# A change to a kernel

A Trainium2 kernel in raw Bass. Each change is traced through the code before it is run; then its result is given, and at the end why.

## The inputs

From the reference program:

~~~python
D_MODEL = 1024
BATCH = 1
SEQ = 256
DEPTH = 2
D_MIX = D_MODEL
CONV_CH = D_MIX // 4
CONV_WIDTH = 31
MLA_HEADS = 6
MLA_NOPE = 64
MLA_ROPE = 32
MLA_V = 64
MLA_Q_RANK = 256
MLA_KV_RANK = 128
DIFF_HEADS = 6
DIFF_HD = 32
DIFF_V = 2 * DIFF_HD
IN_COLS = 2 * CONV_CH + MLA_Q_RANK + MLA_KV_RANK + MLA_ROPE + 3 * DIFF_HEADS * DIFF_V
D_FF = 2816
N_EXPERTS = 8
TOP_K = 2
N_DENSE = (DEPTH + 1) // 2
N_MOE = DEPTH // 2
Q_BLOCK = 128
ROPE_THETA = 10000.0
RMS_EPS = 1e-6
LN_EPS = 1e-5
kernel_name = 'hybrid_conv_mla_diffattn_moe'
_drawn_inputs = setup_inputs
def setup_inputs(seed: int = 0) -> dict:
    key = jax.random.key(seed)
    ks = list(jax.random.split(key, 32))
    def nrm(shape, scale):
        return scale * jax.random.normal(ks.pop(), shape, jnp.float32)
    def gain(shape):
        return 1.0 + nrm(shape, 0.02)
    D, C, L = D_MODEL, CONV_CH, DEPTH
    return {
        'x': nrm((BATCH, SEQ, D), 1.0),
        'attn_norm': gain((L, D)),
        'w_in': nrm((L, D, IN_COLS), D ** -0.5),
        'b_glu': nrm((L, 2 * C), 0.02),
        'w_dw': nrm((L, CONV_WIDTH, C), CONV_WIDTH ** -0.5),
        'b_dw': nrm((L, C), 0.02),
        'conv_ln_g': gain((L, C)),
        'conv_ln_b': nrm((L, C), 0.02),
        'w_pw': nrm((L, C, C), C ** -0.5),
        'b_pw': nrm((L, C), 0.02),
        'q_norm': gain((L, MLA_Q_RANK)),
        'w_uq': nrm((L, MLA_Q_RANK, MLA_HEADS * (MLA_NOPE + MLA_ROPE)), MLA_Q_RANK ** -0.5),
        'kv_norm': gain((L, MLA_KV_RANK)),
        'w_ukv': nrm((L, MLA_KV_RANK, MLA_HEADS * (MLA_NOPE + MLA_V)), MLA_KV_RANK ** -0.5),
        'lambda_q1': nrm((L, DIFF_HD), 0.1),
        'lambda_k1': nrm((L, DIFF_HD), 0.1),
        'lambda_q2': nrm((L, DIFF_HD), 0.1),
        'lambda_k2': nrm((L, DIFF_HD), 0.1),
        'diff_subln': gain((L, DIFF_V)),
        'w_out': nrm((L, D_MIX, D), D_MIX ** -0.5),
        'ffn_norm': gain((L, D)),
        'w_gate_dense': nrm((N_DENSE, D, D_FF), D ** -0.5),
        'w_up_dense': nrm((N_DENSE, D, D_FF), D ** -0.5),
        'w_down_dense': nrm((N_DENSE, D_FF, D), D_FF ** -0.5),
        'w_router': nrm((N_MOE, D, N_EXPERTS), D ** -0.5),
        'w_gate_exp': nrm((N_MOE, N_EXPERTS, D, D_FF), D ** -0.5),
        'w_up_exp': nrm((N_MOE, N_EXPERTS, D, D_FF), D ** -0.5),
        'w_down_exp': nrm((N_MOE, N_EXPERTS, D_FF, D), D_FF ** -0.5),
        'final_norm': gain((D,)),
    }
def setup_inputs(seed=0):
    import zlib
    import numpy as np
    out = dict(_drawn_inputs(seed))
    spreads = {}
    factors = {'b_glu': 3.384,
     'conv_ln_g': 3.262,
     'conv_ln_b': 9.226,
     'q_norm': 8.0,
     'kv_norm': 7.732,
     'final_norm': 26.765,
     'b_pw': 6.217,
     'diff_subln': 4.838,
     'ffn_norm': 3.218}
    for name, (base, spread) in spreads.items():
        noise = np.random.default_rng([zlib.crc32(name.encode()), seed]).standard_normal(out[name].shape)
        drawn = base * np.exp(spread * noise) if base else spread * noise
        out[name] = __import__('jax').numpy.asarray(drawn.astype(out[name].dtype))
    for name, factor in factors.items():
        out[name] = (out[name] * factor).astype(out[name].dtype)
    return out
~~~

## The kernel

This version passes the check below. Parts that the changes do not touch are left out, as marked.

~~~python
import math
from contextlib import ExitStack
import numpy as np
import concourse.bass as bass
from concourse import mybir
ALU = mybir.AluOpType
ACT = mybir.ActivationFunctionType
AX = mybir.AxisListType
F32 = mybir.dt.float32
F32R = mybir.dt.float32r
I32 = mybir.dt.int32
U32 = mybir.dt.uint32
P = 128
D = 1024
T = 256
TT = T // P
KT = D // P
LAYERS = 2
CONV = 256
TAPS = 31
NOPE, ROPE, MV = 64, 32, 64
QR, KR = 256, 128
HEADS = 6
# ... lines 24 to 36 left out
IN_PIECES = [(0, 256), (256, 256), (C_CQ, 256), (C_CKV, KR + ROPE), (C_DQ, 256), (C_DQ + 256, 256),
             (C_DQ + 512, 256), (C_DV, 192), (C_DV + 192, 192)]
NIN = len(IN_PIECES)
# ... lines 40 to 45 left out
NA = 2 * (NIN + NOUT) + NFF
ITEMS_MAX = NE + 3
LAYER_PIECE0 = [0, NIN + NOUT + NFF]
# ... lines 49 to 55 left out
ROPE_AT = {6: (0, 1), 7: (2,)}
KEYS_AT = {7: (0, 1, 2)}
DVE_MID_STEPS = 15
# ... lines 59 to 71 stand in the diff
RV_GAP, RV_CHOSEN = 5, 13
GU0 = 2 * NCH
XU0 = 12
CR = 3 * HEADS
SETUP_V = 5 + 2 * LAYERS + HEADS
# ... lines 77 to 98 left out
V_ATTN, V_BGLU, V_BDW, V_LNG, V_LNB, V_BPW, V_QN, V_KVN, V_FFN, V_SUB, V_END = 0, 16, 24, 28, 32, 36, 40, 44, 46, 62, 64
K_ID = 0
# ... lines 101 to 111 left out
def tables():
# ... lines 113 to 126 left out
    dist = np.concatenate([q - np.arange(P)[None], q + P - np.arange(T)[None]], 1)
# ... lines 128 to 137 left out
def build(nc, a, out):
    with ExitStack() as ctx:
# ... lines 140 to 142 left out
        def sem(name):
            return ctx.enter_context(nc.semaphore(name))
        bank = [ctx.enter_context(nc.psum_tensor(f"bank{i}", [P, 512], F32)) for i in range(8)]
# ... lines 146 to 154 left out
        vecs = sb("vecs", [P, V_END])
# ... lines 156 to 174 left out
        bias = sb("bias", [P, HEADS, 3 * P])
        vec_rows = sb("vec_rows", [V_END, P])
        dw_rows = sb("dw_rows", [LAYERS * TAPS, CONV])
        dw = sb("dw", [P, 2, LAYERS * TAPS])
# ... lines 179 to 200 left out
        u_pad = sb("u_pad", [P, 2, TAPS - 1 + T])
        cv = sb("cv", [P, 2, 2, T])
# ... lines 203 to 256 left out
        sel_hi = hT_hi[:, 0:4, :].rearrange("p a b -> p (a b)").rearrange("p (k s) -> p k s", k=KT)
        sel_lo = hT_lo[:, 0:4, :].rearrange("p a b -> p (a b)").rearrange("p (k s) -> p k s", k=KT)
        y_hi = hT_hi[:, 4:8, :].rearrange("p a b -> p (a b)")
# ... lines 260 to 266 stand in the diff
        ident = consts[:, K_ID:K_ID + P]
        upper = consts[:, K_U:K_U + P]
        iota = consts[:, K_IOTA:K_IOTA + P]
        rotate = consts[0:QD, K_R:K_R + QD]
# ... lines 271 to 276 stand in the diff
        early_in = sem("early_in")
        taps_in = sem("taps_in")
        params_in = sem("params_in")
# ... lines 280 to 288 left out
        setup_v = sem("setup_v")
# ... lines 290 to 297 left out
        proj_evac = sem("proj_evac")
# ... lines 299 to 301 left out
        conv_step = sem("conv_step")
        sigmoid = sem("sigmoid")
        conv_act = sem("conv_act")
# ... lines 305 to 316 left out
        o_ss_mm = sem("o_ss_mm")
        o_ln = sem("o_ln")
        o_rs_done = sem("o_rs_done")
# ... lines 320 to 325 stand in the diff
        acc_part = sem("acc_part")
        x_upd = sem("x_upd")
        sg_done = sem("sg_done")
# ... lines 329 to 471 left out
        def _(pool):
# ... lines 473 to 476 left out
            def zeros():
                nc.gpsimd.memset(u_pad[:, :, 0:TAPS - 1], 0.0).then_inc(const_set, 1)
# ... lines 479 to 494 left out
            for l in range(LAYERS):
# ... lines 496 to 501 left out
                pool.wait_ge(conv_step, CS * l + CS_U - 1)
                for w in range(POOL_TAPS):
                    win = u_pad[:, 1, w:w + T]
                    wc = dw[:, 1, TAPS * l + w:TAPS * l + w + 1]
# ... lines 506 to 508 left out
                    else:
                        pool.wait_ge(pool_taps, POOL_TAPS * l + w)
                        nc.gpsimd.tensor_scalar(tap, win, wc, None, ALU.mult).then_inc(tap_done, 1)
                        pool.wait_ge(tap_done, (POOL_TAPS - 1) * l + w)
# ... lines 513 to 551 left out
        def _(act):
            A = nc.scalar.activation
            def split(n):
# ... lines 555 to 559 left out
                A(hi_of(n)[:, 0:w], t[:, 0:w], ACT.Copy).then_inc(hi_ready, 1)
            def split_expert(i, j):
# ... lines 562 to 564 left out
                A(hi_of(NA + j), t, ACT.Copy).then_inc(hi_ready, 1)
# ... lines 566 to 572 left out
            def norm_evac(j, g0):
                for k in range(KT):
                    if k % 2 == 0:
                        act.wait_ge(hT_mm, 4 * j + k // 2 + 1)
                    A(hT_hi[:, k, :], bank[k // 2][:, (k % 2) * T:(k % 2 + 1) * T], ACT.Copy,
                      scale=vecs[:, g0 + k:g0 + k + 1]).then_inc(hThi_done, 1)
# ... lines 579 to 584 left out
            A(vecs[:], bank[4][:, 0:V_END], ACT.Copy).then_inc(setup_a, 1)
            act.wait_ge(setup_a, 1)
            for l in range(LAYERS):
# ... lines 588 to 597 left out
                if l == 0:
                    act.wait_ge(setup_t, 2)
                    A(dw[:], bank[7][:, 0:2 * LAYERS * TAPS].rearrange("p (c w) -> p c w", c=2),
                      ACT.Copy).then_inc(setup_a, 1)
                def sigmoids(m):
                    A(glu_e[:], glu_e[:], ACT.Ln, bias=ones[:, 0:1]).then_inc(sigmoid, 1)
                    act.wait_ge(sigmoid, 4 * l + 2 * m + 1)
                    A(glu_e[:], glu_e[:], ACT.Exp, scale=-1.0).then_inc(sigmoid, 1)
# ... lines 606 to 609 left out
                def exponentials(k):
                    for i, u in enumerate(units_of(k)):
# ... lines 612 to 615 left out
                        A(e[:, 0:P], s_sb[:, u % 3, 0:P], ACT.Exp, scale=-1.0, bias=neg_max[:, u, 0:1],
                          accum_out=row_sum[:, u, 0:1])
                        A(e[:, P:3 * P], s_sb[:, u % 3, P:3 * P], ACT.Exp, scale=-1.0, bias=neg_max[:, u, 1:2],
                          accum_out=row_sum[:, u, 1:2]).then_inc(exp_done, 1)
                def copy_transposed(k):
# ... lines 621 to 623 left out
                    A(pt_sb[:, k % 2, :], bank[T_BANK[k % 2]][:, 0:3 * P], ACT.Copy).then_inc(pt_mla, 1)
                def scale(k):
                    act.wait_ge(comb_done, HEADS * l + k + 1)
# ... lines 627 to 635 stand in the diff
                        r = A(glu_a[:, 1, :], b[:, T:2 * T], ACT.Identity,
                              bias=vecs[:, V_BGLU + 4 * l + 1:V_BGLU + 4 * l + 2])
                    elif p == 1:
                        if l == 0:
                            act.wait_ge(setup_v, 1)
                        A(glu_e[:, 0, :], b[:, 0:T], ACT.Exp, scale=-1.0,
                          bias=neg_vecs[:, V_BGLU + 4 * l + 2:V_BGLU + 4 * l + 3])
                        r = A(glu_e[:, 1, :], b[:, T:2 * T], ACT.Exp, scale=-1.0,
                              bias=neg_vecs[:, V_BGLU + 4 * l + 3:V_BGLU + 4 * l + 4])
                    elif p == 2:
                        A(cq[:], b[:].rearrange("p (c t) -> p c t", c=2), ACT.Copy)
                        r = A(sq_q[:], b[:].rearrange("p (c t) -> p c t", c=2), ACT.Square)
                    elif p == 3:
                        A(ckv[:], b[:, 0:T], ACT.Copy)
                        A(sq_kv[:], b[:, 0:T], ACT.Square)
                        r = A(kr[:], b[0:QD, T:2 * T], ACT.Copy)
                    elif p < 7:
                        r = A(dqk[:, 2 * (p - 4):2 * (p - 4) + 2, :], b[:].rearrange("p (c t) -> p c t", c=2), ACT.Copy)
                    else:
                        src = b[:, 0:384].rearrange("p (t h d) -> p t h d", t=TT, h=3)
                        if p == 7:
                            A(dv[:, :, 0, :].rearrange("p t (h d) -> p t h d", h=3)[:, :, 0:3:2, :], src[:, :, 0:2, :],
                              ACT.Copy)
                            r = A(dv[:, :, 1, 0:DV], src[:, :, 2, :], ACT.Copy)
                        else:
                            A(dv[:, :, 1, 2 * DV:], src[:, :, 0, :], ACT.Copy)
                            r = A(dv[:, :, 2, :].rearrange("p t (h d) -> p t h d", h=3)[:, :, 0:3:2, :],
                                  src[:, :, 1:3, :], ACT.Copy)
                    r.then_inc(proj_evac, 1)
                    if p == 1:
                        act.wait_ge(proj_evac, NIN * l + 2)
                        sigmoids(0)
                    if p < NIN - 1:
                        split(n0 + 3 + p)
                    if l == 0 and p == 1:
                        act.wait_ge(params_in, 16 * N_PARAMS)
                        A(upper_r[:], upper, ACT.Copy)
                        A(tok_r[:].rearrange("p t n -> p (t n)"), consts[:, K_TOK:K_TOK + 2 * TT], ACT.Copy)
                        A(ones_r[:], ones[:], ACT.Copy)
                        A(wr_parts[:, :, 0, :], wr[:], ACT.Copy).then_inc(setup_a, 1)
                        act.wait_ge(setup_v, 3)
                        A(lam_exp[:], lam_dot[:], ACT.Exp).then_inc(setup_a, 1)
                    if p == 4:
                        mid(0)
                        A(rs[:, 0, :], bank[0][:, 0:T], ACT.Ln, scale=1.0 / QR, bias=eps_rms[:])
                        A(rs[:, 1, :], bank[0][:, T:2 * T], ACT.Ln, scale=1.0 / KR, bias=eps_rms[:]).then_inc(conv_act, 1)
                        act.wait_ge(conv_act, CA * l + 1)
                        mid_inc(A(rs[:], rs[:], ACT.Exp, scale=-0.5))
                    if p == 5:
                        for r3 in range(3):
                            mid(1 + r3)
                            mid_inc(A(q_m[:, 2 * r3:2 * r3 + 2, :],
                                      bank[1 + r3][0:QD, :].rearrange("p (h t) -> p h t", h=2), ACT.Copy))
                    if p == 6:
                        for t in range(TT):
                            mid(5 + t)
                            mid_inc(A(v_m[:, t].rearrange("p r (h d) -> p r h d", h=3)[:, :, 0:3:2, :],
                                      bank[1 + t][:, 0:HEADS * MV].rearrange("p (r h d) -> p r h d", r=HEADS // 2, h=2),
                                      ACT.Copy))
                        act.wait_ge(mid_dve, DVE_MID_STEPS * l + 6)
                        mid_inc(A(k_m[NOPE:QD, :, :], kr[NOPE:QD, :].unsqueeze(1).broadcast_to([ROPE, HEADS, T]),
                                  ACT.Copy))
                    if p in KEYS_AT:
                        for r3 in KEYS_AT[p]:
                            mid(10 + r3)
                            mid_inc(A(k_m[0:NOPE, 2 * r3:2 * r3 + 2, :],
# ... lines 702 to 707 stand in the diff
                        exponentials(k)
                    j = (k - 4) // 2
                    if k % 2 == 0 and 0 <= j < 3:
                        act.wait_ge(pv_mm, SLOTS * l + 2 * j + 2)
                        A(o_sq, bank[O_BANK[j % 2]][:, 0:T], ACT.Square).then_inc(o_squared, 1)
                    j = (k - 5) // 2
                    if k % 2 == 1 and 0 <= j < 3:
# ... lines 715 to 717 left out
                        A(o_rs, bank[O_BANK[j % 2]][:, T:2 * T], ACT.Ln, scale=1.0 / DV, bias=eps_ln[:]
                          ).then_inc(o_ln, 1)
                        act.wait_ge(o_ln, 3 * l + j + 1)
                        A(o_rs, o_rs, ACT.Exp, scale=-0.5).then_inc(o_rs_done, 1)
                    j = (k - 7) // 2
                    if k % 2 == 1 and 0 <= j < 3:
                        act.wait_ge(o_normed, 3 * l + j + 1)
                        A(hT_hi[:, 5 + j, :], o_y, ACT.Copy).then_inc(cat_hi["diff"], 1)
                    j = (k - 4) // 2
                    if k % 2 == 0 and 3 <= j < 6:
                        act.wait_ge(pv_mm, SLOTS * l + 2 * j + 2)
                        A(hT_hi[:, 2 + 5 - j, :], bank[O_BANK[j % 2]][:, 0:T], ACT.Copy).then_inc(cat_hi["mla"], 1)
                    if HEADS <= k - 2 < SLOTS:
# ... lines 731 to 736 stand in the diff
                            A(hT_hi[:, c, :], bank[7][:, c * T:(c + 1) * T], ACT.Identity,
# ... lines 738 to 758 stand in the diff
                f0 = n0 + NIN + NOUT
                for m in range(2):
                    if l == 0:
# ... lines 762 to 765 left out
                if l == 0:
                    norm_evac(1, V_FFN)
                    for j, (kind, c) in enumerate(ORDER):
                        if j + 2 < NFF:
                            split(f0 + j + 2)
                        if kind == "U":
# ... lines 772 to 776 left out
                            for f in range(2):
# ... lines 778 to 780 left out
                                A(d_hi[:, c % 2, f, :], d_prod[:, c % 2, f, :], ACT.Copy).then_inc(act_hi, 1)
# ... lines 782 to 784 left out
            A(lg_t[:], bank[4][0:2 * NE, 0:T], ACT.Copy).then_inc(logits_out, 1)
            for t in range(TT):
                act.wait_ge(h_rows, t + 1)
                A(ht_hi[:, t, :], xn[:, t, :], ACT.Copy).then_inc(ht_split, 1)
            act.wait_ge(route_v, RV_GAP)
            A(e2[:], gap[:], ACT.Exp).then_inc(route_a, 1)
            def first_gather_evac():
                for h in range(4):
# ... lines 793 to 795 left out
                    A(part[:, h0:h0 + 4, :], b[:].rearrange("p (k s) -> p k s", k=4), ACT.Copy).then_inc(gathered, 1)
            def fetched_evac(i):
                for h in range(2):
                    act.wait_ge(gather_mm, 4 + 2 * i + h + 1)
                    A(sel_hi[:, 4 * h:4 * h + 4, :], bank[6 + h][:].rearrange("p (k s) -> p k s", k=4),
                      ACT.Copy).then_inc(gathered, 1)
            def item(i, more):
                for j, (kind, c, part) in enumerate(E_ORDER):
# ... lines 804 to 813 left out
                    if kind == "U" and c == 2 and part == 0:
                        act.wait_ge(onehot_tmm, i + 1)
                        A(onehot_t[:], bank[6][:, 0:TT * P].rearrange("p (t s) -> p t s", t=TT),
                          ACT.Copy).then_inc(onehot_tdone, 1)
                    tc = transposed_after(kind, c, part)
                    if tc is not None:
# ... lines 820 to 823 left out
                        A(m_hi[:, tc % 2, 0:nf, :], bank[2 + tc % 2][:, 0:nf * P].rearrange("p (f s) -> p f s", f=nf),
                          ACT.Copy).then_inc(act_hi, 1)
                fetched_evac(i)
                act.wait_ge(piece_used, expert_done(i, "D", EC - 1))
                for h in range(2):
                    A(y_hi[:, h * 512:(h + 1) * 512], bank[4 + h][:], ACT.Copy).then_inc(yhi_done, 1)
# ... lines 830 to 840 left out
        def _(dve):
# ... lines 842 to 877 left out
            def add_to_x(q, done, a, banks):
# ... lines 879 to 883 left out
                V.tensor_tensor(x[:, t, n * 512:(n + 1) * 512], x[:, t, n * 512:(n + 1) * 512], banks[q][:],
                                ALU.add).then_inc(x_upd, 1)
# ... lines 886 to 891 left out
            V.tensor_scalar(neg_vecs[:], vecs[:], -1.0, None, ALU.mult).then_inc(setup_v, 1)
            for l in range(LAYERS):
# ... lines 894 to 898 left out
                def setup():
                    dve.wait_ge(params_in, 16 * N_PARAMS)
                    V.tensor_tensor(lam_prod[:], lam_in[:, 0:4:2], lam_in[:, 1:4:2], ALU.mult).then_inc(setup_v, 1)
                    dve.wait_ge(setup_v, 2)
                    V.tensor_reduce(lam_dot[:], lam_prod[:], AX.X, ALU.add).then_inc(setup_v, 1)
                    for h in range(HEADS):
                        slope = 2.0 ** (-8.0 * (h + 1) / HEADS)
                        V.scalar_tensor_tensor(bias[:, h, :], dist, -slope * HD ** 0.5, mask, ALU.mult, ALU.add).then_inc(setup_v, 1)
                    for m in range(LAYERS):
                        li = 0.8 - 0.6 * math.exp(-0.3 * m)
                        V.tensor_scalar(sub_g[:, m:m + 1], vecs[:, V_SUB + m:V_SUB + m + 1], 1.0 - li, None, ALU.mult
                                        ).then_inc(setup_v, 1)
                def setup_lambda():
                    dve.wait_ge(setup_a, 4)
                    V.tensor_tensor(wr_parts[:, :, 1, :], wr[:], wr_parts[:, :, 0, :].bitcast(F32), ALU.subtract
                                    ).then_inc(setup_v, 1)
                    V.tensor_tensor(neg_lam[:], lam_exp[:, 1], lam_exp[:, 0], ALU.subtract).then_inc(setup_v, 1)
                    dve.wait_ge(setup_v, SETUP_V - LAYERS)
                    for m in range(LAYERS):
                        li = 0.8 - 0.6 * math.exp(-0.3 * m)
                        V.tensor_scalar(neg_lam[:, m:m + 1], neg_lam[:, m:m + 1], -li, None, ALU.add).then_inc(setup_v, 1)
                cs = [CS * l]
                ms_ = [DVE_MID_STEPS * l]
                def conv(ins):
                    cs[0] += 1
                    ins.then_inc(conv_step, 1)
# ... lines 925 to 958 stand in the diff
                    for c in range(2):
                        conv(V.tensor_tensor(u_pad[:, c, TAPS - 1:], glu_a[:, c, :], glu_e[:, c, :], ALU.mult))
                    dve.wait_ge(conv_step, cs[0])
                def latents():
                    dve.wait_ge(mid_act, ACT_MID_STEPS * l + 1)
                    for c in range(2):
                        mids(V.scalar_tensor_tensor(cq[:, c, :], cq[:, c, :],
                                                    vecs[:, V_QN + 2 * l + c:V_QN + 2 * l + c + 1], rs[:, 0, :],
                                                    ALU.mult, ALU.mult))
                    mids(V.scalar_tensor_tensor(ckv[:], ckv[:], vecs[:, V_KVN + l:V_KVN + l + 1], rs[:, 1, :],
                                                ALU.mult, ALU.mult))
                def rope_q(pairs):
                    for r3 in pairs:
# ... lines 972 to 979 left out
                        mids(V.tensor_tensor(pair, pair, rot[:], ALU.add))
# ... lines 981 to 984 left out
                def maxima(k):
                    for u in units_of(k):
# ... lines 987 to 989 left out
                        if u < 2 * HEADS:
                            sc, bi = HD ** -0.5, bias[:, u // 2, :]
                        else:
                            sc, bi = QD ** -0.5, mask
                        if l == 0 and u == 0:
                            dve.wait_ge(setup_v, SETUP_V)
                        for b, (c0, c1) in enumerate(((0, P), (P, 3 * P))):
                            V.tensor_tensor_reduce(s_sb[:, u % 3, c0:c1], bank[S_BANK[u % 3]][:, c0:c1], bi[:, c0:c1],
                                                   -sc, 3e38, ALU.add, ALU.min, neg_max[:, u, b:b + 1]
                                                   ).then_inc(s_max, 1)
                def combine(k):
# ... lines 1001 to 1016 left out
                    V.scalar_tensor_tensor(e[:, 0, 0:P], e[:, 1, 0:P], ratio[:, k, 0:1], e[:, 0, 0:P],
                                           ALU.mult, ALU.add)
                    V.scalar_tensor_tensor(e[:, 0, P:3 * P], e[:, 1, P:3 * P], ratio[:, k, 1:2], e[:, 0, P:3 * P],
                                           ALU.mult, ALU.add).then_inc(comb_done, 1)
                for p in range(NIN):
                    if p < NIN - 1:
# ... lines 1023 to 1031 left out
                    if p == 5:
# ... lines 1033 to 1036 left out
                        mids(V.tensor_tensor(kr[:], kr[:], rot[:, 0, :], ALU.add))
                    if p == 7:
                        maxima(0)
                    if p in ROPE_AT:
# ... lines 1041 to 1047 stand in the diff
                    if 0 <= k - 2 < HEADS:
                        dve.wait_ge(pt_mm, SLOTS * l + k - 1)
                        if SLOTS * l + k - 2 >= 2:
                            dve.wait_ge(pv_mm, SLOTS * l + k - 3)
                        V.tensor_copy(pt_sb[:, k % 2, :], bank[T_BANK[k % 2]][:, 0:3 * P]).then_inc(pt_diff, 1)
# ... lines 1053 to 1060 left out
                    if k % 2 == 0 and 0 <= j < 3:
# ... lines 1062 to 1064 left out
                        V.scalar_tensor_tensor(o_y, bank[O_BANK[j % 2]][:, 0:T], sub_g[:, l:l + 1], o_rs,
                                               ALU.mult, ALU.mult).then_inc(o_normed, 1)
                    j = (k - 4) // 2
                    if k % 2 == 0 and 3 <= j < 6:
# ... lines 1069 to 1075 stand in the diff
                            dve.wait_ge(cat_hi["conv"], 2 * l + 2)
                            V.scalar_tensor_tensor(hT_lo[:, c, :], bank[7][:, c * T:(c + 1) * T],
                                                   vecs[:, V_BPW + 2 * l + c:V_BPW + 2 * l + c + 1],
                                                   hT_hi[:, c, :].bitcast(F32), ALU.add, ALU.subtract
# ... lines 1080 to 1098 stand in the diff
                split(n0 + 12)
                f0 = n0 + NIN + NOUT
                if l == 0:
# ... lines 1102 to 1104 left out
                update_and_norm(2 * l + 1, lambda q: add_to_x(q, out_done(l), 2 * l, [bank[b] for b in OUT_BANK]))
# ... lines 1106 to 1139 left out
            step(V.tensor_tensor(lg[:], lg[:], parts[:, :, 0], ALU.add))
# ... lines 1141 to 1154 left out
            step(V.tensor_scalar(less1[:], chosen[:].bitcast(F32), -1.0, None, ALU.add), wait=False)
# ... lines 1156 to 1181 left out
            step(V.tensor_tensor(g_item[:, :, 0:NE], gw[:, 0], gw[:, 1], ALU.add), wait=False)
            step(V.tensor_scalar(over[:], cnt[:], float(P), None, ALU.is_gt))
            step(V.tensor_tensor_scan(incl[:], ones[:, 0:NE], over[:], 0.0, ALU.mult, ALU.add))
            step(V.tensor_scalar(pos_hi[:], pos_item[:, :, 0:NE], -float(P), None, ALU.add), wait=False)
# ... lines 1186 to 1191 left out
            for j in range(3):
                for t in range(TT):
                    for src, dst in ((pos_hi, pos_item), (g_item, g_item)):
                        step(V.tensor_tensor_reduce(junk[:, m, :], sel[:, j, :], src[:, t, 0:NE], 1.0, 0.0, ALU.mult,
                                                    ALU.add, dst[:, t, NE + j:NE + j + 1]), wait=False)
# ... lines 1197 to 1258 left out
        def _(pe):
            M = nc.tensor.matmul
            def mm3(o, lh, ll, rh, rl, start, stop):
                M(o, lh, rh, start=start, stop=False)
                M(o, lh, rl, start=False, stop=False)
                return M(o, ll, rh, start=False, stop=stop)
            def norm_transposes(j):
                for t in range(TT):
                    pe.wait_ge(xn_ready, TT * j + t + 1)
                    for b in range(4):
                        for kk in range(2):
                            k = 2 * b + kk
                            r = nc.tensor.transpose(bank[b][:, kk * T + t * P:kk * T + (t + 1) * P],
                                                    xn[:, t, k * P:(k + 1) * P], ident)
# ... lines 1273 to 1276 left out
            for l in range(LAYERS):
                n0 = LAYER_PIECE0[l]
                if l == 0:
                    nc.tensor.transpose(bank[4][:, 0:V_END], vec_rows[:], ident[0:V_END, 0:V_END]).then_inc(setup_t, 1)
                norm_transposes(2 * l)
                if l == 0:
                    pe.wait_ge(taps_in, 16)
                    nt = LAYERS * TAPS
                    for c in range(2):
                        r = nc.tensor.transpose(bank[7][:, c * nt:(c + 1) * nt], dw_rows[:, c * P:(c + 1) * P],
                                                ident[0:nt, 0:nt])
# ... lines 1288 to 1292 left out
                    else:
                        pe.wait_ge(mid_dve, DVE_MID_STEPS * l + MID_DVE[gp])
                def project(p):
# ... lines 1296 to 1305 stand in the diff
                        for m, (c0, cn) in enumerate(cols):
                            for k in range(KT):
                                if p == 0 and m == 0:
# ... lines 1309 to 1314 left out
                                tok = slice(t * P, (t + 1) * P)
                                r = mm3(b[:, t * 192:(t + 1) * 192], hT_hi[:, k, tok], hT_lo[:, k, tok],
                                        wh[:, k, :], wl[:, k, :], k == 0, k == KT - 1)
# ... lines 1318 to 1325 stand in the diff
                            pe.wait_ge(s_max, 2 * (UNITS * l + u - 2))
                        h, _ = head_of(k)
                        if k < HEADS:
                            r0 = (h % 2) * DV + (u % 2) * HD
                            q, kk = dqk[r0:r0 + HD, h // 2, :], dqk[r0:r0 + HD, 3 + h // 2, :]
                        else:
                            q, kk = q_m[:, h, :], k_m[:, h, :]
# ... lines 1333 to 1340 stand in the diff
                        pe.wait_ge(proj_evac, NIN * l + 4)
                        for c in range(2):
                            M(bank[0][:, 0:T], ones[:], sq_q[:, c, :], start=c == 0, stop=c == 1)
                        M(bank[0][:, T:2 * T], ones[:], sq_kv[:], start=True, stop=True).then_inc(mid_mm, 1)
                    if p == 5:
                        pe.wait_ge(small_in, 48 * (l + 1))
                        pe.wait_ge(mid_dve, DVE_MID_STEPS * l + 3)
                        for r3 in range(3):
                            for hh in range(2):
                                h = 2 * r3 + hh
                                for c in range(2):
                                    r = M(bank[1 + r3][0:QD, hh * T:(hh + 1) * T], w_uq[:, c, h * QD:(h + 1) * QD],
# ... lines 1353 to 1355 left out
                        M(bank[0][0:QD, 0:T], rotate, kr[:], start=True, stop=True).then_inc(mid_mm, 1)
                    if p == 6:
                        for t in range(TT):
                            mid_start(5 + t)
                            wv = w_ukv[:].rearrange("p (h n) -> p h n", h=HEADS)[:, :, NOPE:]
                            M(bank[1 + t][:, 0:HEADS * MV], ckv[:, t * P:(t + 1) * P], wv, start=True, stop=True
                              ).then_inc(mid_mm, 1)
                    if p in ROPE_AT:
                        for r3 in ROPE_AT[p]:
                            mid_start(7 + r3)
                            M(bank[MID_BANK[7 + r3]][0:QD, :], rotate,
                              q_m[:, 2 * r3:2 * r3 + 2, :].rearrange("p h t -> p (h t)"), start=True, stop=True
                              ).then_inc(mid_mm, 1)
                    if p in KEYS_AT:
                        for r3 in KEYS_AT[p]:
                            mid_start(10 + r3)
                            for hh in range(2):
                                h = 2 * r3 + hh
                                r = M(bank[MID_BANK[10 + r3]][0:NOPE, hh * T:(hh + 1) * T],
# ... lines 1375 to 1392 left out
                def values(k):
# ... lines 1394 to 1403 left out
                    o, pt = bank[O_BANK[j % 2]], pt_sb[:, k % 2, :]
                    if not odd:
                        M(o[:, 0:T], v[:, 0, :], pt[:, 0:T], start=True, stop=False)
                        r = M(o[:, P:T], v[:, 1, :], pt[:, T:3 * P], start=False, stop=False)
                    else:
                        M(o[:, P:T], v[:, 1, :], pt[:, T:3 * P], start=False, stop=False)
                        r = M(o[:, 0:T], v[:, 0, :], pt[:, 0:T], start=False, stop=True)
                    r.then_inc(pv_mm, 1)
                def output(i):
                    n = n0 + NIN + i
                    pe.wait_ge(lo_ready, n + 1)
                    for g, count in (("diff", 3), ("mla", 1), ("conv", 2), ("mla", 3))[i:i + 1]:
                        pe.wait_ge(cat_lo[g], {"diff": 3, "conv": 2, "mla": 3}[g] * l + count)
# ... lines 1417 to 1420 left out
                    for kk, q in order:
# ... lines 1422 to 1426 left out
                        r = mm3(bank[OUT_BANK[q]][:], hT_hi[:, k, t * P:(t + 1) * P], hT_lo[:, k, t * P:(t + 1) * P],
# ... lines 1428 to 1433 left out
                for k in range(SLOTS + 1):
                    if k + 2 < SLOTS:
                        scores(k + 2)
                    if k == SLOTS:
                        pe.wait_ge(conv_step, CS * (l + 1))
                        for m in range(2):
                            for c in range(2):
                                r = M(bank[7][:, m * T:(m + 1) * T], w_pw[:, c, m * P:(m + 1) * P], glu_a[:, c, :],
# ... lines 1442 to 1445 left out
                    j = (k - 3) // 2
                    if k % 2 == 1 and 0 <= j < 3:
                        pe.wait_ge(o_squared, 3 * l + j + 1)
# ... lines 1449 to 1463 stand in the diff
                for i in range(2, NOUT):
                    output(i)
                norm_transposes(2 * l + 1)
                if l == 0:
                    f0 = n0 + NIN + NOUT
# ... lines 1469 to 1497 left out
            pe.wait_ge(setup_v, SETUP_V)
            for k in range(KT):
                pe.wait_ge(hTlo_done, 3 * KT + k + 1)
                w = wr_parts[:, k].rearrange("p m e -> p (m e)")
                M(bank[4][0:2 * NE, 0:T], w, hT_hi[:, k, :], start=k == 0, stop=False)
                r = M(bank[4][0:2 * NE, 0:T], w, hT_lo[:, k, :], start=False, stop=k == KT - 1)
            r.then_inc(logits_mm, 1)
            pe.wait_ge(logits_out, 1)
            for t in range(TT):
                r = nc.tensor.transpose(bank[4][:, T + t * 2 * NE:T + (t + 1) * 2 * NE], lg_t[:, t * P:(t + 1) * P],
                                        ident[0:2 * NE, 0:2 * NE])
# ... lines 1509 to 1514 left out
            M(bank[5][:, 2 * NE:3 * NE], ones_r[:], chosen[:, 1, :], start=False, stop=True).then_inc(route_mm, 1)
# ... lines 1516 to 1622 left out
~~~

## The check

Each version is built for the chip and then run in the instruction-level simulator with its race detector on. The run must end, and the outputs must be finite and agree with the reference within bounds. A version can fail by a data race, a semaphore race, a deadlock, NaN or inf, wrong values, a read of memory that it has not written, or a refusal by the build. The simulator fills memory that was never written with NaN and refuses most reads of bytes that still belong to an earlier tile. The race detector takes semaphore waits and drains, with what follows from them, as order. Queue order serves between TensorE's matmuls and transposes, except in the row-tile case below; on another engine it does not order a compute instruction's write after an earlier compute instruction's read, whatever the distance. It also counts as data races, when nothing orders them, two engines on one PSUM bank and 32-partition quadrant, reads included; two matmuls from different row tiles of one tiling mode into one bank and quadrant; and two Pool instructions in which different Q7 cores both read or both write the same 16 partitions, the cores being counted from each operand's start partition. A wait on an engine's compute instruction covers its earlier compute instructions. Most reads of SBUF or PSUM bytes last written under another tensor's name are refused, padding included.

## Change 1, to the kernel above

~~~diff
--- before.py
+++ after.py
@@ -59,13 +59,16 @@
 MID_DVE = {4: 5, 7: 8, 8: 11, 9: 14}
 UNITS = 3 * HEADS
 SLOTS = 2 * HEADS
-S_BANK, T_BANK, O_BANK = (5, 6, 4), (3, 0), (1, 2)
-OUT_BANK = (5, 6, 4, 3)
-TAPS_AT = [0, 0, 8, 9, 8, 7, 5, 2, 1]
-CA = 5
+IN_BANK = (4, 5, 6, 7, 4, 5, 6, 4, 5)
+S_BANK, T_BANK, O_BANK = (6, 4, 5), (3, 0), (1, 2)
+OUT_BANK = (6, 4, 5, 3)
+CA = 6
 CS_U = 3
 POOL_TAPS = 22
-CS_TAPS = CS_U - 1 + TAPS + (TAPS - POOL_TAPS) + 1
+PE_TAPS = [(0, w) for w in range(TAPS)] + [(1, w) for w in range(POOL_TAPS, TAPS)]
+TAP_GROUP = 5
+DIAGS = 5
+CS_TAPS = CS_U
 CS_CENTRED = CS_TAPS + 1
 CS_NORMED = CS_CENTRED + 1
 CS = CS_NORMED + 3
@@ -260,7 +263,6 @@
         y_lo = hT_lo[:, 4:8, :].rearrange("p a b -> p (a b)")
         spare = xn[:].rearrange("p t d -> p (t d)")
         pt_sb = spare[:, 0:6 * P].rearrange("p (s n) -> p s n", s=2)
-        tap1 = spare[:, 6 * P:6 * P + 2 * T].rearrange("p (s t) -> p s t", s=2)
         m_sg, m_prod = spare[:, 0:EW], spare[:, EW:2 * EW]
         xg = spare[:, 2 * EW:2 * EW + D]
         o_sq, o_rs, o_y, tap = (spare[:, 6 * P + m * T:6 * P + (m + 1) * T] for m in range(4))
@@ -271,6 +273,8 @@
         blocks = consts[:, K_BLK:K_BLK + P]
         mask = tabs[:, K_MASK:K_MASK + 3 * P]
         dist = tabs[:, K_DIST:K_DIST + 3 * P]
+        diag = [dist[:, m * P:(m + 1) * P] for m in range(3)] + \
+               [spare[:, 6 * P + 4 * T + m * P:6 * P + 4 * T + (m + 1) * P] for m in range(2)]
         cos = tabs[0:QD, K_COS:K_COS + T]
         sin = tabs[0:QD, K_SIN:K_SIN + T]
         x_in = [sem(f"x_in{t}") for t in range(TT)]
@@ -320,6 +324,8 @@
         o_normed = sem("o_normed")
         tap_done = sem("tap_done")
         pool_taps = sem("pool_taps")
+        diag_set = sem("diag_set")
+        tap_mm = sem("tap_mm")
         GROUPS = ("conv", "diff", "mla")
         cat_hi = {g: sem(f"cat_hi_{g}") for g in GROUPS}
         cat_lo = {g: sem(f"cat_lo_{g}") for g in GROUPS}
@@ -627,9 +633,16 @@
                     u, e = units_of(k)[0], e_sb[:, k % 3, 0, :]
                     A(e[:, 0:P], e[:, 0:P], ACT.Copy, scale=coef[:, u, 0:1])
                     A(e[:, P:3 * P], e[:, P:3 * P], ACT.Copy, scale=coef[:, u, 1:2]).then_inc(scaled_diff, 1)
+                def diagonals(g):
+                    for m in range(TAP_GROUP * g, TAP_GROUP * (g + 1)):
+                        c, w = PE_TAPS[m]
+                        if m >= DIAGS:
+                            act.wait_ge(tap_mm, len(PE_TAPS) * l + m - DIAGS + 1)
+                        A(diag[m % DIAGS], ident, ACT.Copy, scale=dw[:, c, TAPS * l + w:TAPS * l + w + 1]
+                          ).then_inc(diag_set, 1)
                 for p in range(NIN):
                     act.wait_ge(piece_used, in_done(l, p))
-                    b = bank[4 + p % 4]
+                    b = bank[IN_BANK[p]]
                     if p == 0:
                         A(glu_a[:, 0, :], b[:, 0:T], ACT.Identity,
                           bias=vecs[:, V_BGLU + 4 * l:V_BGLU + 4 * l + 1])
@@ -702,6 +715,10 @@
                                       bank[MID_BANK[10 + r3]][0:NOPE, :].rearrange("p (h t) -> p h t", h=2), ACT.Copy))
                     if p == 7:
                         exponentials(0)
+                    if p >= 4:
+                        if l == 0 and p == 4:
+                            act.wait_ge(setup_v, SETUP_V)
+                        diagonals(p - 4)
                 scale(0)
                 for k in range(SLOTS + 3):
                     if 1 <= k < SLOTS:
@@ -731,6 +748,8 @@
                         copy_transposed(k - 2)
                     if 2 <= k <= HEADS:
                         scale(k - 1)
+                    if k < 3:
+                        diagonals(5 + k)
                     if k == 13:
                         mid(15)
                         for c in range(2):
@@ -738,21 +757,25 @@
                               bias=vecs[:, V_BPW + 2 * l + c:V_BPW + 2 * l + c + 1]).then_inc(cat_hi["conv"], 1)
                         split(n0 + 11)
                     if k == 5:
+                        act.wait_ge(tap_mm, len(PE_TAPS) * (l + 1))
+                        A(cv[:, 0, 0, :], bank[7][:, 0:T], ACT.Identity,
+                          bias=vecs[:, V_BDW + 2 * l:V_BDW + 2 * l + 1]).then_inc(conv_act, 1)
+                    if k == 8:
                         act.wait_ge(conv_step, CS * l + CS_CENTRED)
                         A(glu_e[:], cv[:, 1], ACT.Square).then_inc(conv_act, 1)
-                    if k == 7:
+                    if k == 9:
                         mid(14)
                         A(ln_rs[:], bank[7][:, 0:T], ACT.Ln, scale=1.0 / CONV, bias=eps_ln[:]).then_inc(conv_act, 1)
-                        act.wait_ge(conv_act, CA * l + 3)
+                        act.wait_ge(conv_act, CA * l + 4)
                         A(ln_rs[:], ln_rs[:], ACT.Exp, scale=-0.5).then_inc(conv_act, 1)
-                    if k == 9:
+                    if k == 10:
                         act.wait_ge(conv_step, CS * l + CS_NORMED)
                         for c in range(2):
                             r = A(glu_e[:, c, :], cv[:, 0, c, :], ACT.Exp,
                                   scale=neg_vecs[:, V_LNG + 2 * l + c:V_LNG + 2 * l + c + 1],
                                   bias=neg_vecs[:, V_LNB + 2 * l + c:V_LNB + 2 * l + c + 1])
                         r.then_inc(conv_act, 1)
-                    if k == 10:
+                    if k == 11:
                         act.wait_ge(conv_act, CA * (l + 1))
                         sigmoids(1)
                 split(n0 + 12)
@@ -925,34 +948,10 @@
                 def mids(ins):
                     ms_[0] += 1
                     ins.then_inc(mid_dve, 1)
-                tap_list = []
-                for w in range(TAPS):
-                    tap_list.append((0, w))
-                    if w < TAPS - POOL_TAPS:
-                        tap_list.append((1, POOL_TAPS + w))
-                last_tap = {}
-                def taps(count):
-                    for c, w in tap_list[:count]:
-                        win = u_pad[:, c, w:w + T]
-                        wc = dw[:, c, TAPS * l + w:TAPS * l + w + 1]
-                        b = V_BDW + 2 * l + c
-                        if c in last_tap:
-                            dve.wait_ge(conv_step, last_tap[c])
-                        if w == 0:
-                            conv(V.tensor_scalar(cv[:, 0, c, :], win, wc, vecs[:, b:b + 1], ALU.mult, ALU.add))
-                        elif c not in last_tap:
-                            conv(V.tensor_scalar(tap1[:, w % 2, :], win, wc, None, ALU.mult))
-                        else:
-                            out, old = (tap1[:, w % 2, :], tap1[:, (w + 1) % 2, :]) if c else \
-                                       (cv[:, w % 2, 0, :], cv[:, (w + 1) % 2, 0, :])
-                            conv(V.scalar_tensor_tensor(out, win, wc, old, ALU.mult, ALU.add))
-                        last_tap[c] = cs[0]
-                    del tap_list[:count]
                 def join_taps():
                     dve.wait_ge(pool_taps, POOL_TAPS * (l + 1))
-                    dve.wait_ge(conv_step, cs[0])
-                    conv(V.tensor_tensor(cv[:, 0, 1, :], cv[:, (POOL_TAPS - 1) % 2, 1, :], tap1[:, (TAPS - 1) % 2, :],
-                                         ALU.add))
+                    dve.wait_ge(tap_mm, len(PE_TAPS) * (l + 1))
+                    conv(V.tensor_tensor(cv[:, 0, 1, :], bank[7][:, T:2 * T], cv[:, (POOL_TAPS - 1) % 2, 1, :], ALU.add))
                 def glu():
                     dve.wait_ge(sigmoid, 4 * l + 2)
                     dve.wait_ge(const_set, N_CONST + 3 * (l + 1))
@@ -1041,7 +1040,6 @@
                         rope_q(ROPE_AT[p])
                     if p == 8:
                         combine(0)
-                    taps(TAPS_AT[p])
                 for k in range(SLOTS + 3):
                     if 1 <= k < SLOTS:
                         maxima(k)
@@ -1069,7 +1067,7 @@
                         dve.wait_ge(cat_hi["mla"], 3 * l + j - 2)
                         V.tensor_tensor(hT_lo[:, 2 + 5 - j, :], bank[O_BANK[j % 2]][:, 0:T],
                                         hT_hi[:, 2 + 5 - j, :].bitcast(F32), ALU.subtract).then_inc(cat_lo["mla"], 1)
-                    if k == 1:
+                    if k == 5:
                         join_taps()
                     if k == 13:
                         for c in range(2):
@@ -1080,19 +1078,19 @@
                                                    ).then_inc(cat_lo["conv"], 1)
                     if k == 13:
                         split(n0 + 11)
-                    if k == 4:
+                    if k == 7:
                         dve.wait_ge(mid_mm, MID * l + 14)
                         mean = bank[7][:, 0:T].unsqueeze(1).broadcast_to([P, 2, T])
                         conv(V.scalar_tensor_tensor(cv[:, 1], mean, -1.0 / CONV, cv[:, 0], ALU.mult, ALU.add))
-                    if k == 8:
-                        dve.wait_ge(conv_act, CA * l + 4)
+                    if k == 10:
+                        dve.wait_ge(conv_act, CA * l + 5)
                         conv(V.tensor_tensor(cv[:, 0], cv[:, 1], ln_rs[:].unsqueeze(1).broadcast_to([P, 2, T]), ALU.mult))
                         dve.wait_ge(conv_step, cs[0])
                         for c in range(2):
                             conv(V.tensor_scalar(glu_a[:, c, :], cv[:, 0, c, :],
                                                  vecs[:, V_LNG + 2 * l + c:V_LNG + 2 * l + c + 1],
                                                  vecs[:, V_LNB + 2 * l + c:V_LNB + 2 * l + c + 1], ALU.mult, ALU.add))
-                    if k == 11:
+                    if k == 12:
                         dve.wait_ge(sigmoid, 4 * l + 4)
                         dve.wait_ge(conv_step, cs[0])
                         conv(V.tensor_tensor(glu_a[:], glu_a[:], glu_e[:], ALU.mult))
@@ -1296,10 +1294,10 @@
                     n = n0 + p
                     pe.wait_ge(lo_ready, n + 1)
                     if p >= 4:
-                        pe.wait_ge(proj_evac, NIN * l + p - 3)
+                        pe.wait_ge(proj_evac, NIN * l + (p - 2 if p >= 7 else p - 3))
                     elif l == 0 and p in (0, 3):
                         pe.wait_ge(setup_a, 1 if p == 0 else 2)
-                    b = bank[4 + p % 4]
+                    b = bank[IN_BANK[p]]
                     wh, wl = in_piece_view(hi_of(n), p), in_piece_view(lo_of(n), p)
                     if p < 7:
                         cols = [(0, P), (P, P)] if p != 3 else [(0, P), (KR - NOPE, QD)]
@@ -1318,8 +1316,8 @@
                     r.then_inc(piece_used, 1)
                 def scores(k):
                     for u in units_of(k):
-                        if u == 0:
-                            pe.wait_ge(proj_evac, NIN * l + 7)
+                        if u <= 1:
+                            pe.wait_ge(proj_evac, NIN * l + 7 + u)
                         if u == 2:
                             pe.wait_ge(proj_evac, NIN * (l + 1))
                         if u >= 3:
@@ -1333,8 +1331,18 @@
                         b = bank[S_BANK[u % 3]]
                         M(b[:, 0:P], q[:, 0:P], kk[:, 0:P], start=True, stop=True)
                         M(b[:, P:3 * P], q[:, P:2 * P], kk[:, :], start=True, stop=True).then_inc(s_mm, 1)
+                def taps(g):
+                    for m in range(TAP_GROUP * g, TAP_GROUP * (g + 1)):
+                        c, w = PE_TAPS[m]
+                        if m == 0:
+                            pe.wait_ge(conv_step, CS * l + CS_U - 1)
+                        pe.wait_ge(diag_set, len(PE_TAPS) * l + m + 1)
+                        M(bank[7][:, c * T:(c + 1) * T], diag[m % DIAGS], u_pad[:, c, w:w + T],
+                          start=m in (0, TAPS), stop=m in (TAPS - 1, len(PE_TAPS) - 1)).then_inc(tap_mm, 1)
                 for p in range(NIN):
                     project(p)
+                    if p >= 5:
+                        taps(p - 5)
                     if p == 7:
                         scores(0)
                     if p == 4:
@@ -1449,15 +1457,18 @@
                         M(bank[O_BANK[j % 2]][:, T:2 * T], blocks, o_sq, start=True, stop=True).then_inc(o_ss_mm, 1)
                     if k >= 1:
                         values(k - 1)
+                    if k < 4:
+                        taps(4 + k)
                     if k < SLOTS:
                         transposes(k)
-                    if k == 2:
+                    if k == 6:
                         pe.wait_ge(conv_step, CS * l + CS_TAPS)
+                        pe.wait_ge(conv_act, CA * l + 2)
                         for c in range(2):
                             r = M(bank[7][:, 0:T], ones[:], cv[:, 0, c, :], start=c == 0, stop=c == 1)
                         r.then_inc(mid_mm, 1)
-                    if k == 5:
-                        pe.wait_ge(conv_act, CA * l + 2)
+                    if k == 8:
+                        pe.wait_ge(conv_act, CA * l + 3)
                         for c in range(2):
                             r = M(bank[7][:, 0:T], ones[:], glu_e[:, c, :], start=c == 0, stop=c == 1)
                         r.then_inc(mid_mm, 1)
~~~

### Trace

1. The hunks in order:
   - Constants: IN_BANK, S_BANK, T_BANK, O_BANK, OUT_BANK, CA 5→6, PE_TAPS, CS_TAPS = CS_U.
   - `tap1` goes. Five `diag` slots come, three in `dist` and two at the end of `spare`. Semaphores `diag_set` and `tap_mm` are new.
   - ACT: `diagonals(g)` at p 4..8 and k 0..2, the IN_BANK evacuations, a bank 7 evacuation into `cv[:, 0, 0, :]` at k==5, and later steps moved and renumbered.
   - DVE: the tap code goes, `join_taps` reads bank 7, and it moves to k==5. The later conv steps move.
   - PE: new evacuation waits, scores waits, `taps(g)` at p 5..8 and k 0..3, and the mean and variance matmuls move to k 6 and 8.

2. Counts. PE_TAPS holds 31 + 9 = 40 entries, which is 8 groups of 5. ACT makes groups 0..4 at p 4..8 and 5..7 at k 0..2. PE uses groups 0..3 at p 5..8 and 4..7 at k 0..3. Per layer conv_step is 2 (u_pad), 3 (join), 4 (centred), 5 (normed), 7, 8, and CS = 3+1+1+3 = 8. conv_act is Ln of rs 1, cv evacuation 2, Square 3, Ln 4, Exp 5, Exp 6. The waits of +2 (PE k 6), +3 (PE k 8), +4 (ACT), +5 (DVE) and CA*(l+1) match.

3. Projection banks. p=7 takes bank 4 after p=4 and waits `p - 2` = 5. p=8 takes bank 5 after p=5 and waits 6. p=4, 5, 6 wait 1, 2, 3 for pieces 0, 1, 2. Score unit 0 takes bank 6 and waits 7. Unit 1 takes bank 4, last read by piece 7, and waits 8. Unit 2 takes bank 5 and waits 9. All are correct.

4. Who owns the bytes of `diag`? `spare` has 2048 columns. The two slots start at 768+1024 = 1792 and end at 2048, beyond `tap` (1536..1792). The old xn there is read by transposes, and `norm_evac` has made ACT wait on hT_mm for them. The slots in `dist` have readers in DVE `setup()`; ACT waits for SETUP_V = 15, which is 1+2+6+2+2+2, so those reads are over. Whether the omitted DVE lines place `setup_lambda` early enough is not printed; its printed need is setup_a 4, met by ACT at p==1. Slot reuse at m≥5 waits for tap m-5. For m=5 that is tap_mm 1, and for m=39 it is 35. DVE passes tap_mm 40(l+1) before it can reach the next xn rewrite.

5. Are the tap operands and the accumulation sound? `diag` in `tabs` and `spare` is an SBUF operand, and the output is 256 columns of bank 7. Start is on m=0 and m=31. The second start clears the bank's bits, but group 0 has ended at m=30, and the Trainium skill on PSUM says only the bits are cleared, not the data. Bank 7 was last used by piece 3. Its evacuation precedes the first diag_set on ACT, and PE also waits `NIN * l + 4` at p==4. u_pad is covered by conv_step 2. Channel 1 gets no second bias, since the removed `tap1` path added none; channel 0 gets V_BDW in the evacuation.

6. Can the diagonals deadlock? ACT k=1 group 6 needs tap_mm 26..30, which is PE k=1 after `values(0)`. That needs the DVE copy at k=2, which comes after `maxima(2)`, whose slots need exponentials of units 1 and 2. Those are issued at ACT k=0 or 1 before `diagonals(6)`. ACT k=2 group 7 needs taps(6), after `values(1)`, so the DVE copy at k=3 is needed. It needs transposes(1), fed by scale(1), issued before `diagonals(7)`. Unit 7's maximum needs unit 4's exponential, also earlier at ACT k=2. The printed lines show no cycle.

7. Buffer cv. Pool ends in cv[:, 1, 1] (w=21), and the join reads it after pool_taps 22(l+1) and writes cv[:, 0, 1]. ACT writes cv[:, 0, 0], other bytes. PE k 6 waits for both writers. The DVE centring at k 7 waits mid_mm, which carries both. Layer 1's writes follow the conv_step chain of layer 0.

8. Bank 7 after the last tap has two readers. ACT, k==5: `act.wait_ge(tap_mm, len(PE_TAPS) * (l + 1))`, then `A(cv[:, 0, 0, :], bank[7][:, 0:T], ...)`. DVE, k==5: `dve.wait_ge(pool_taps, ...)`, `dve.wait_ge(tap_mm, ...)`, then a tensor_tensor reading `bank[7][:, T:2 * T]`. Both cover all 128 partitions of one 2 KiB bank: bytes 0..1023 and 1024..2047. Does anything order them?

9. ACT before DVE would need DVE to wait on conv_act ≥ 2 or on a later ACT instruction. Before the join DVE waits on the pool count, tap_mm 40 and the earlier slot work. Exponentials through slot 5 and the o_rs work of k=5 are issued on ACT before the bank 7 read, so waiting for them does not cover it. Exponentials of slot 6 come after, but DVE consumes them only past its k=5. Pool's tap loop waits on conv_step, pool_taps and tap_done, with no ACT step that late.

10. DVE before ACT would need ACT to wait for conv_step 3 or later DVE work. ACT at k=5 calls `scale(4)`, which waits comb_done 6l... more exactly HEADS*l + 5, from slot 4. That combine is issued at DVE k=4, before the join. Exponentials of slot 5 wait on maxima(5), issued at the top of DVE k=5, also before it. `CS_CENTRED` is awaited only at ACT k==8. PE's k 6 matmul waits for both readers and so orders neither against the other.

11. The Trainium skill on PSUM says ScalarE and VectorE reads of one bank and quadrant collide even at disjoint columns. The shared wait on tap_mm releases both reads at the same point. The nearby bank 7 pairs are ordered: the k==7 mean read on DVE precedes ACT's variance read through conv_step and PE, and the k==13 pair has cat_hi between.

12. Ranking: counts, slots, banks of the projections and the deadlock paths close on the printed lines. The unordered ACT and DVE reads of bank 7 remain, present in each layer on every run since no semaphore joins them. The forecast is a report of a PSUM bank conflict between the cv evacuation and `join_taps` in layer 0.

Verdict before the run: it fails with a data race (chance of passing: 5 in 100).

### Result

The version failed with a data race.

~~~text
PsumBankConflict: PSUM bank conflict (core 0): Activation READ(bank7) and the earlier DVE READ(bank7) both use PSUM bank 7, partitions 0-31, and nothing orders them: the earlier instruction is DVE instruction #128 and engine Activation is only synchronized with DVE instructions through #127.
Prior Instruction I-2823 : DVE TensorTensor wait:S[tap_mm]>=40 out=[dt.float32@cv_set+256:[[1024, 128], [1, 256]]] in=[dt.float32@bank7_set+256:[[512, 128], [1, 256]], dt.float32@cv_set+768:[[1024, 128], [1, 256]]] op=AluOpType.add  update:S[conv_step]++1
Current Instruction I-1486 : ACT Activation wait:S[tap_mm]>=40 out=[dt.float32@cv_set:[[1024, 128], [1, 256]]] in=[dt.float32@bank7_set:[[512, 128], [1, 256]], dt.float32@vecs_set+24:[[64, 128], [1, 1]], 1, 0] func=ActivationFunctionType.Identity  update:S[conv_act]++1
~~~

## Trying a fix

Step 8 found this pair: ACT I-1486, the `cv[:, 0, 0, :]` evacuation, and DVE I-2823, the join, read bank 7 after `tap_mm` 40. ACT is synchronized only through DVE #127; the join is #128. A `conv_act` wait before the join supplies the missing order.

~~~diff
--- before.py
+++ after.py
@@ -952,4 +952,5 @@
                     dve.wait_ge(pool_taps, POOL_TAPS * (l + 1))
                     dve.wait_ge(tap_mm, len(PE_TAPS) * (l + 1))
+                    dve.wait_ge(conv_act, CA * l + 2)
                     conv(V.tensor_tensor(cv[:, 0, 1, :], bank[7][:, T:2 * T], cv[:, (POOL_TAPS - 1) % 2, 1, :], ALU.add))
                 def glu():
~~~

In each layer the join now starts after ACT's evacuation, whose increment brings `conv_act` to 2, then 8. No count moves. ACT needs `maxima(5)` and `scale(4)` first, both fed by DVE work issued before the join, so no cycle shows. Later bank 7 reads are already chained. What remains is a hidden fault in left-out lines, likely Pool's refill of `u_pad` or the middle banks. Chance of passing: 77 in 100.

The patched version passed the check.

The run confirms, for the checker, that the pair is ordered and no other fault stops the version; it was not run on a chip. The patch cures the fault and gives up the overlap of the two reads. An ACT wait on `conv_step` for the join would serve too. The forecast's doubts about `u_pad` and the middle banks guessed at left-out lines, and the pass removes both.

## Why change 1 failed

The deciding rule, two engines on one bank and quadrant with reads included, stands in the message and in the Trainium skill's PSUM page. Measured on trn2, such reads raise an error status and mostly return wrong data. A chip would be harmed whenever the reads overlap. Before the change the tap sums stayed in SBUF (`cv`, `tap1`), so neither read existed.

The trace in hindsight. The forecast was right. Steps 8 to 10 decided it. The result confirms the pair, the bank and layer 0 (`>=40`). One detail of step 6 is false: unit 1 belongs to slot 0, and its exponential is issued by `exponentials(0)` at p==7, not at ACT k=0 or 1. It still comes before `diagonals(6)`, so the step's conclusion stands.

Two claims rested on left-out lines. Step 5 says bank 7 was "last used by piece 3", though `MID_BANK` is not printed. Step 10 places the combine for slot 4 "at DVE k=4", though that loop line is not printed. The message has ACT synchronized through DVE #127, the instruction just before the join, while `maxima(5)` is followed by the `pt_sb` copy. That speaks against step 10 and fits a combine for slot 4 issued at DVE k=5, directly before the join. Either place is before the join, so the conclusion of step 10 stands.

The pass of the patched version settles, for the checker, step 6's deadlock doubt and step 4's doubt about where `setup_lambda` is called. Recounted, the semaphore figures hold: CS is 8, CA is 6, SETUP_V is 15, and there are 40 TensorE taps per layer.

To carry over. When a change moves accumulation into a PSUM bank and splits its evacuation between ScalarE and VectorE, check for a chain of waits from one read to the other wherever both touch the same 32-partition quadrant. A shared wait on the matmuls does not order the readers, and disjoint columns of one bank do not separate them.
